# A change to a kernel

A Trainium2 kernel in Tile. Each change is traced through the code before it is run; then its result is given, and at the end why.

## The inputs

From the reference program:

~~~python
D_MODEL = 1024
BATCH = 1
SEQ = 512
DEPTH = 1
N_MEM = 256
NSA_WIDTH = D_MODEL // 2
HG_WIDTH = D_MODEL - NSA_WIDTH
NSA_HEAD_DIM = 64
NSA_HEADS = NSA_WIDTH // NSA_HEAD_DIM
NSA_KV_GROUPS = 2
NSA_HPG = NSA_HEADS // NSA_KV_GROUPS
CMP_BLOCK = 32
CMP_STRIDE = 16
CMP_HIDDEN = 256
SEL_BLOCK = 64
SEL_TOP_N = 16
WINDOW = 512
Q_BLOCK = 128
FORCE_BONUS = 1.0e4
HG_KEY_DIM = 128
HG_VAL_DIM = 128
HG_HEADS = HG_WIDTH // HG_VAL_DIM
HG_CHUNK = 64
XA_HEADS = 4
XA_HEAD_DIM = D_MODEL // XA_HEADS
MOE_GROUPS = 4
MOE_EXPERTS_PER_GROUP = 8
MOE_N_EXPERTS = MOE_GROUPS * MOE_EXPERTS_PER_GROUP
MOE_TOP_K = 2
MOE_D_FF = 512
MOE_BLOCK = 128
DEEPNORM_ALPHA = (2.0 * DEPTH) ** 0.25
DEEPNORM_BETA = (8.0 * DEPTH) ** -0.25
LN_EPS = 1e-5
RMS_EPS = 1e-6
NEG_INF = -1e30
NSA_Q_COLS = NSA_HEADS * NSA_HEAD_DIM
NSA_KV_COLS = NSA_KV_GROUPS * NSA_HEAD_DIM
NSA_GATE_COLS = NSA_HEADS * 3
HG_QF_COLS = HG_HEADS * HG_KEY_DIM
HG_IV_COLS = HG_HEADS * HG_VAL_DIM
~~~

The reference program's inputs, by name, type and shape:

~~~text
x: float32 [1, 512, 1024]
mem: float32 [1, 256, 1024]
w_in: float32 [1, 1024, 3352]
cmp_pe_k: float32 [1, 32, 64]
cmp_pe_v: float32 [1, 32, 64]
cmp_w1_k: float32 [1, 2048, 256]
cmp_w2_k: float32 [1, 256, 64]
cmp_w1_v: float32 [1, 2048, 256]
cmp_w2_v: float32 [1, 256, 64]
nsa_norm_g: float32 [1, 512]
hg_lb_logits: float32 [2, 512]
hg_norm_g: float32 [1, 128]
w_out: float32 [1, 1024, 1024]
ln1_g: float32 [1, 1024]
ln1_b: float32 [1, 1024]
xa_wq: float32 [1, 1024, 1024]
xa_wk: float32 [1, 1024, 1024]
xa_wv: float32 [1, 1024, 1024]
xa_wo: float32 [1, 1024, 1024]
ln2_g: float32 [1, 1024]
ln2_b: float32 [1, 1024]
moe_w_group: float32 [1, 1024, 4]
moe_b_group: float32 [1, 4]
moe_w_expert: float32 [1, 1024, 32]
moe_b_expert: float32 [1, 32]
moe_w_gate: float32 [1, 32, 1024, 512]
moe_w_up: float32 [1, 32, 1024, 512]
moe_w_down: float32 [1, 32, 512, 1024]
ln3_g: float32 [1, 1024]
ln3_b: float32 [1, 1024]
~~~

## The kernel

This version passes the check below. Parts that the changes do not touch are left out, as marked.

~~~python
from contextlib import ExitStack
from itertools import zip_longest
import numpy as np
import concourse.bacc as bacc
import concourse.bass as bass
import concourse.tile as tile
from concourse import mybir
from concourse.bass_utils import run_bass_kernel_spmd
F32 = mybir.dt.float32
F32R = mybir.dt.float32r
BF16 = mybir.dt.bfloat16
I32 = mybir.dt.int32
U8 = mybir.dt.uint8
AF = mybir.ActivationFunctionType
OP = mybir.AluOpType
AX = mybir.AxisListType
P = 128
S = 512
D = 1024
NT = S // P
KD = D // P
NEG = -1e30
ALPHA = 2.0 ** 0.25
LN_EPS = 1e-5
RMS_EPS = 1e-6
NE = 32
FF = 512
RING_B, RING_C = 5, 5
NOWHERE = 65536.0
COUNT = "an expert has 512 tokens at most"
FITS = "a block starts below the number of token-expert pairs, 1024"
def body(ctx, tc, A, out):
    nc = tc.nc
    V, SC, PO, PE, SP = nc.vector, nc.scalar, nc.gpsimd, nc.tensor, nc.sync
    const = ctx.enter_context(tc.tile_pool(name="const", bufs=1))
    lnp = ctx.enter_context(tc.tile_pool(name="lnp", bufs=4))
    psum = ctx.enter_context(tc.tile_pool(name="psum", bufs=1, space=bass.MemoryType.PSUM))
    cA = ctx.enter_context(ExitStack())
    cna = cA.enter_context(tc.tile_pool(name="cna", bufs=1))
    soft = cA.enter_context(tc.tile_pool(name="soft", bufs=2))
    strm = cA.enter_context(tc.tile_pool(name="strm", bufs=3))
    one = cA.enter_context(tc.tile_pool(name="one", bufs=1))
    res = cA.enter_context(tc.tile_pool(name="res", bufs=1))
    cR = ctx.enter_context(ExitStack())
    two = cR.enter_context(tc.tile_pool(name="two", bufs=1, side="right"))
    def slot(tag, name, shape, dt=F32):
        pool = res if tag[0] == "x" else one if tag[0] == "r" else two
        return pool.tile([P] + list(shape), dt, name=name, tag=tag)
    BANKS = {"ps": 4, "pj": 2, "ph": 2}
    turn = [0]
    def bank(name, tag=None):
        if tag is None:
            tag = ("ps", "pj", "ps", "ph", "ps", "pj", "ps", "ph")[turn[0] % 8]
            turn[0] += 1
        return psum.tile([P, 512], F32, name=name, tag=tag, bufs=BANKS[tag])
    def f(ap):
        return ap.bitcast(F32)
    def mm(o, l, r, start, stop):
        PE.matmul(o, l, r, start=start, stop=stop, skip_group_check=True)
    def mm3(o, lh, ll, rh, rl, start, stop):
        mm(o, lh, rh, start, False)
        mm(o, lh, rl, False, False)
        mm(o, ll, rh, False, stop)
    def parts(hi, lo, src, scale=None):
        if scale is None:
            SC.copy(hi, src)
            V.tensor_tensor(lo, src, f(hi), OP.subtract)
        else:
            SC.activation(hi, src, AF.Copy, scale=scale)
            V.scalar_tensor_tensor(lo, src, scale, f(hi), op0=OP.mult, op1=OP.subtract)
    SC.preload_act_table_set("natural_log_exp_and_others")
    xn = [slot(f"r{a}", f"xn{a}", [2, D]) for a in range(2)]
    for i in range(NT):
        (SP if i % 2 == 0 else SC).dma_start(xn[i // 2][:, i % 2, :], A["x"][0, i * P:(i + 1) * P, :])
    jmp = soft.tile([P, P], F32, name="jmp", tag="Pt")
    PO.iota(jmp, pattern=[[1, P]], base=0, channel_multiplier=-1, allow_small_or_imprecise_dtypes=True)
    ident = const.tile([P, P], F32, name="ident")
    V.tensor_scalar(ident, jmp, 0.0, None, op0=OP.is_equal)
    identb = cna.tile([P, P], BF16, name="identb")
    V.tensor_scalar(identb, jmp, 0.0, None, op0=OP.is_equal)
    maskb = cna.tile([P, P], BF16, name="maskb")
    V.tensor_scalar(maskb, jmp, 0.0, NEG, op0=OP.is_gt, op1=OP.mult)
    before = const.tile([P, P], BF16, name="before")
    V.tensor_scalar(before, jmp, 0.0, None, op0=OP.is_gt)
    onesb = const.tile([P, P], BF16, name="onesb")
    PO.memset(onesb, 1.0)
    ones = cna.tile([P, P], F32, name="ones")
    PO.memset(ones, 1.0)
    epsr = const.tile([P, 2], F32, name="epsr")
    PO.memset(epsr[:, 0:1], RMS_EPS)
    PO.memset(epsr[:, 1:2], LN_EPS)
    sm = soft.tile([48, P], F32, name="sm", tag="Pt")
    PO.memset(sm, 0.0)
    SP.dma_start(sm[0:8, :], A["hg_lb_logits"].rearrange("r (h k) -> (r h) k", k=P))
    SP.dma_start(sm[8:12, :], A["nsa_norm_g"].rearrange("o (c p) -> (o c) p", p=P))
    SP.dma_start(sm[12:13, :], A["hg_norm_g"])
    SP.dma_start(sm[16:32, :], A["cmp_pe_k"][0].rearrange("(j r) d -> j (r d)", r=2))
    SP.dma_start(sm[32:48, :], A["cmp_pe_v"][0].rearrange("(j r) d -> j (r d)", r=2))
    win = A["w_in"][0]
    def stream(todo, look=2, place={}, rows=(0, 1), in_order=0, on_dve=0):
        halves = [(n, a) for n in range(len(todo)) for a in range(2)]
        raws = {}
        for n in range(len(halves) + look):
            if n < len(halves):
                t, a = halves[n]
                w = sum(s.shape[1] for s in todo[t])
                raw = cna.tile([P, 4, w], F32, name="raw", tag="raw", bufs=3)
                c = 0
                for s in todo[t]:
                    SP.dma_start(raw[:, :, c:c + s.shape[1]], s[rows[a] * 512:(rows[a] + 1) * 512, :].rearrange("(k p) c -> p k c", p=P))
                    c += s.shape[1]
                raws[n] = raw
            if n >= look:
                raw = raws.pop(n - look)
                if n - look in place:
                    hl = slot(place[n - look], "hl", [2, 4, raw.shape[2]], F32R)
                else:
                    hl = strm.tile([P, 2, 4, raw.shape[2]], F32R, name="hl", tag="hl", bufs=3)
                cp = SC.copy(hl[:, 0], raw)
                if n - look < in_order:
                    tc.keep_in_program_order(cp)
                (V if n - look < on_dve else PO).tensor_tensor(hl[:, 1], raw, f(hl[:, 0]), OP.subtract)
                yield hl
    def proj_parts(ws, rhs, outs):
        for a in range(2):
            w = next(ws)
            for c, o in enumerate(outs):
                cs = slice(c * P, (c + 1) * P)
                for k in range(4):
                    n = 4 * a + k
                    mm3(o, w[:, 0, k, cs], w[:, 1, k, cs], rhs(0, n), rhs(1, n), n == 0, n == KD - 1)
                yield
    def proj_T(ws, rhs, outs):
        for _ in proj_parts(ws, rhs, outs):
            pass
    def proj_N(ws, lhs, outs, ends=None):
        for a in range(2):
            w = next(ws)
            for i, o in enumerate(outs):
                for k in range(4):
                    n = 4 * a + k
                    mm3(o, lhs(0, n, i), lhs(1, n, i), w[:, 0, k, :], w[:, 1, k, :], n == 0 and i % 2 == 0, n == KD - 1)
                if a == 1 and ends:
                    ends(i)
    def halves_of_banks(name, n, tag=None):
        bs = [bank(name, tag) for _ in range(n // 2)]
        return bs, [bs[i // 2][:, (i % 2) * 256:(i % 2) * 256 + 256] for i in range(n)]
    def cols(c, n):
        return win[:, c:c + n]
    c0 = 1304
    CF, CQ, CI, CG = c0 + 512, c0, c0 + 1024, c0 + 1536
    todo = [[cols(512, 256)], [cols(768, 128), cols(1024, 128)], [cols(0, 256)], [cols(256, 256)],
            [cols(896, 128), cols(1152, 128)], [cols(1280, 128)],
            [cols(CF, 256)], [cols(CF + 256, 256)], [cols(CQ, 256)], [cols(CQ + 256, 256)],
            [cols(CI, 256)], [cols(CI + 256, 256)], [cols(CG, 256)], [cols(CG + 256, 256)]]
    ws = stream(todo, in_order=2, on_dve=1)
    xT = [[slot(f"t{2 * r + a}", f"xT{r}{a}", [4, S], F32R) for a in range(2)] for r in range(2)]
    for i in range(NT):
        for a in range(2):
            ps = bank("pst")
            for k in range(4):
                PE.transpose(ps[:, k * P:(k + 1) * P], xn[i // 2][:, i % 2, (4 * a + k) * P:(4 * a + k + 1) * P], ident)
            ts = slice(i * P, (i + 1) * P)
            parts(xT[0][a][:, :, ts], xT[1][a][:, :, ts], ps.rearrange("p (k t) -> p k t", t=P))
    def x_rhs(r, n):
        return xT[r][n // 4][:, n % 4, :]
    def x_lhs(r, n, i):
        return xT[r][n // 4][:, n % 4, i * P:(i + 1) * P]
    CT = slot("r3", "CT", [2, 2, S])
    pk = [bank("psc") for _ in range(2)]
    proj_T(ws, x_rhs, pk)
    for s in range(2):
        for g in range(2):
            a = slice(g * 64, g * 64 + 64)
            SC.copy(CT[0:64, s, g, :], pk[s][a, :])
            V.tensor_copy(CT[64:128, s, g, 0:S - 1], pk[s][a, 1:S])
    KK = [slot(f"k{s}", f"KK{s}", [2, 2, S], F32R) for s in range(2)]
    pk = [bank("psk") for _ in range(2)]
    proj_T(ws, x_rhs, pk)
    for s in range(2):
        for g in range(2):
            a = slice(g * 64, g * 64 + 64)
            for r in range(2):
                b = slice(r * 64, r * 64 + 64)
                parts(KK[s][b, g, 0, :], KK[s][b, g, 1, :], pk[s][a, :])
    ps = bank("pssm")
    PE.transpose(ps[:, 0:48], sm, ident[:48, :48])
    smT = cna.tile([P, 48], F32, name="smT")
# ... lines 189 to 191 left out
    lbt = cna.tile([P, 4, 4], F32, name="lbt")
    l0, l1 = smT[:, 0:4], smT[:, 4:8]
    V.tensor_tensor(lbt[:, 0, :], l0, l1, OP.max)
    V.tensor_tensor(lbt[:, 1, :], l0, lbt[:, 0, :], OP.subtract)
    V.tensor_tensor(lbt[:, 2, :], l1, lbt[:, 0, :], OP.subtract)
    SC.activation(lbt[:, 1:3, :], lbt[:, 1:3, :], AF.Exp)
    V.tensor_tensor(lbt[:, 3, :], lbt[:, 1, :], lbt[:, 2, :], OP.add)
    V.reciprocal(lbt[:, 3, :], lbt[:, 3, :])
    lb = cna.tile([P, 2, 4], F32, name="lb")
    V.tensor_tensor(lb[:, 0, :], lbt[:, 1, :], lbt[:, 3, :], OP.mult)
    V.tensor_scalar(lb[:, 1, :], lb[:, 0, :], -1.0, 1.0, op0=OP.mult, op1=OP.add)
    lm = cna.tile([P, 8, P], U8, name="lm")
    xor = soft.tile([P, 2, P], I32, name="xor", tag="PT", bufs=3)
# ... lines 205 to 207 left out
    xf = soft.tile([P, 2, P], F32, name="xf", tag="PT", bufs=3)
# ... lines 209 to 215 left out
    QS = [slot(f"q{a}", f"QS{a}", [4, S], F32R) for a in range(2)]
    for pc in range(2):
        pq = [bank("psq") for _ in range(2)]
        proj_T(ws, x_rhs, pq)
        for cc in range(2):
            for r in range(2):
                a, b = slice(r * 64, r * 64 + 64), slice(64 - r * 64, 128 - r * 64)
                parts(QS[pc][a, 2 * cc + r, :], QS[pc][b, 2 * cc + r, :], pq[cc][a, :], 0.125)
    w1 = []
    for jq, tg in enumerate(("r0", "r1", "r2", "x1")):
        w1.append(slot(tg, f"w1{jq}", [2, 4, 256]))
        for s, nm in enumerate(("k", "v")):
            tc.keep_in_program_order(SP.dma_start(
                w1[jq][:, s], A[f"cmp_w1_{nm}"][0, jq * 512:(jq + 1) * 512, :].rearrange("(j p) c -> p j c", p=P)))
    VN = slot("r5", "VN", [2, NT * 256])
    CMs = VN[:, 1].rearrange("p (a c) -> p a c", a=2)
    VN = VN[:, 0].rearrange("p (i c) -> p i c", c=256)
    bs, os_ = halves_of_banks("psv", NT)
    proj_N(ws, x_lhs, os_)
    for n in range(2):
        SC.copy(VN[:, 2 * n:2 * n + 2, :], bs[n].rearrange("p (i c) -> p i c", c=256))
    pg = bank("psg")
    proj_T(ws, x_rhs, [pg])
    gT = soft.tile([24, S], F32, name="gT", tag="Pt")
    SC.copy(gT, pg[0:24, :])
    ps = bank("psg2")
    for i in range(NT):
        PE.transpose(ps[:, i * 24:(i + 1) * 24], gT[:, i * P:(i + 1) * P], ident[:24, :24])
    G = cna.tile([P, NT, 24], F32, name="G")
    V.tensor_scalar(G, ps[:, 0:96].rearrange("p (i c) -> p i c", c=24), -80.0, None, op0=OP.max)
    SC.activation(G, G, AF.Exp, scale=-1.0)
    V.tensor_scalar(G, G, 1.0, None, op0=OP.add)
    V.reciprocal(G, G)
# ... lines 249 to 251 left out
    for s in range(2):
        for g in range(2):
            win_v = CT[:, s, g, :].rearrange("p (a b) -> p a b", b=16)
            for jh in range(2):
                src = win_v[:, jh:jh + 31, 0:16:2].rearrange("p i j -> p j i")
                pe_b = peT[s][:, 8 * jh:8 * jh + 8].unsqueeze(2).to_broadcast([P, 8, 31])
                V.tensor_tensor(Bt[s][:, 8 * jh:8 * jh + 8, 32 * g:32 * g + 31], src, pe_b, OP.add)
    psc = bank("pscmp", "ph")
    spare = slot("x0", "cmp", [2048])
    w2 = []
    for s, nm in enumerate(("k", "v")):
# ... lines 263 to 271 left out
    hid = soft.tile([P, 2, 256], F32, name="hid", tag="PT", bufs=3)
# ... lines 273 to 275 left out
    V.tensor_scalar(hu, hu, 0.044715, 1.0, op0=OP.mult, op1=OP.add)
    V.tensor_tensor(hu, hu, hid, OP.mult)
    V.tensor_scalar(hu, hu, -20.0, None, op0=OP.max)
    SC.activation(hu, hu, AF.Exp, scale=-2.0 * float(np.sqrt(2.0 / np.pi)))
    V.tensor_scalar(hu, hu, 1.0, None, op0=OP.add)
    V.reciprocal(hu, hu)
    V.tensor_tensor(hid, hid, hu, OP.mult)
    ps = bank("pshT", "ph")
# ... lines 284 to 290 left out
    ps = bank("pskc", "ph")
    for c in range(2):
        mm(ps[:, 0:64], w2[0][:, c, :], hT[:, c, 0:64], c == 0, c == 1)
    KC = slot("r2", "KC", [2, 8, P], F32R)
# ... lines 295 to 299 left out
    VC = cna.tile([P, 2, 2, P], F32, name="VC")
    PO.memset(VC, 0.0)
    for g in range(2):
        ps = bank("psvc", "ph")
# ... lines 304 to 310 left out
    V.tensor_scalar(cval, cval, 0.0, None, op0=OP.is_ge)
    V.memset(cval[:, :, 31:32], 0.0)
    V.tensor_scalar(cneg, cval, -1.0, -NEG, op0=OP.add, op1=OP.mult)
    CC = slot("r3", "CC", [2, 2, S])
    ScT, PcT = CC[:, 0], CC[:, 1]
    for g in range(2):
        ps = bank("psct", "ph")
# ... lines 318 to 321 left out
    for i in range(NT):
        ps = bank("psc2", "ph")
# ... lines 324 to 326 left out
        st = soft.tile([P, 3, 8], F32, name="sct")
# ... lines 328 to 338 left out
        ps = bank("psc3", "ph")
# ... lines 340 to 344 left out
    ON = slot("x1", "ON", [4, S])
    def nsa_pair(hp, fill=None):
        g = hp // 2
        oT = bank("oT", "ps")
        PTs = {}
        for b in range(2):
            for r in range(2):
                h = 2 * hp + r
                Pt = soft.tile([P, 1280], F32, name="Pt")
                st = soft.tile([P, 3, 4], F32, name="st")
                for i in range(NT):
                    n = (i + 1) * P
                    nn = max(n, 256)
                    ps = bank("pss", "ps")
                    q_ = QS[g][:, h % 4, i * P:(i + 1) * P]
                    mm(ps[:, 0:nn], q_, KK[b][:, g, 0, 0:nn], True, False)
                    mm(ps[:, 0:nn], q_, KK[b][:, g, 1, 0:nn], False, False)
                    mm(ps[:, n - P:n], identb, maskb, False, True)
                    V.tensor_reduce(st[:, 0, i:i + 1], ps[:, 0:n], AX.X, OP.max, negate=True)
                    SC.activation(Pt[:, offp[i]:offp[i] + n], ps[:, 0:n], AF.Exp, bias=st[:, 0, i:i + 1],
                                  accum_out=st[:, 1, i:i + 1])
                if fill:
                    next(fill)
                V.reciprocal(st[:, 2, :], st[:, 1, :])
                V.tensor_tensor(st[:, 2, :], st[:, 2, :], G[:, :, 3 * h + 1 + b], OP.mult)
                for i in range(NT):
                    n = (i + 1) * P
                    V.tensor_scalar(Pt[:, offp[i]:offp[i] + n], Pt[:, offp[i]:offp[i] + n], st[:, 2, i:i + 1], None,
                                    op0=OP.mult)
                PT = soft.tile([P, 1280], F32, name="PT", bufs=3)
                for js in ((0,), (1, 3), (2,)):
                    ps = bank("pspt", "ps")
                    c = 0
                    for j in js:
                        for i in range(j, NT):
                            t = PE.transpose(ps[:, c:c + P], Pt[:, offp[i] + j * P:offp[i] + (j + 1) * P], ident)
                            if fill and i == 0:
                                tc.keep_in_program_order(t)
                            c += P
                    o0 = offt[js[0]]
                    (V.tensor_copy if js[0] == 1 else SC.copy)(PT[:, o0:o0 + c], ps[:, 0:c])
                PTs[r] = PT
                yield
            for j in range(NT):
                for r in range(2):
                    n = (NT - j) * P
                    mm(oT[r * 64:(r + 1) * 64, j * P:S], VN[:, j, b * P + g * 64:b * P + g * 64 + 64],
                       PTs[r][:, offt[j]:offt[j] + n], b == 0 and j == 0, False)
        mm(oT, VC[:, g, hp % 2, :], PcT[:, g, :], False, True)
        SC.copy(ON[:, hp, :], oT)
    Q0 = slot("x0", "Q0", [4, S])
    F_ = slot("r0", "F", [4, S])
    K_ = slot("r1", "K", [4, S])
    def hgrn_f():
        for c in range(2):
            pf = [bank("psf", "pj") for _ in range(2)]
            proj_T(ws, x_rhs, pf)
            hs = slice(2 * c, 2 * c + 2)
            for n in range(2):
                V.tensor_scalar(K_[:, 2 * c + n, :], pf[n], -43.0, None, op0=OP.max)
            SC.activation(K_[:, hs], K_[:, hs], AF.Exp, scale=-1.0)
            SC.activation(K_[:, hs], K_[:, hs], AF.Ln, bias=1.0)
            SC.activation(K_[:, hs], K_[:, hs], AF.Exp, scale=-1.0)
            for n in range(2):
                h = 2 * c + n
                V.tensor_scalar(K_[:, h], K_[:, h], 1.0, lb[:, 1, h:h + 1], op0=OP.min, op1=OP.mult)
                V.tensor_scalar(F_[:, h], K_[:, h], lb[:, 0, h:h + 1], None, op0=OP.add)
                V.tensor_scalar(K_[:, h], K_[:, h], lb[:, 1, h:h + 1], -1.0, op0=OP.subtract, op1=OP.mult)
    def hgrn_q():
        for c in range(2):
            pf = [bank("psq", "pj") for _ in range(2)]
            proj_T(ws, x_rhs, pf)
            for n in range(2):
                SC.copy(Q0[:, 2 * c + n], pf[n])
    HI = slot("r4", "HI", [NT, 512])
    def hgrn_i():
        for c in range(2):
            bs, os_ = halves_of_banks("psi", NT, "pj")
            proj_N(ws, x_lhs, os_)
            for n in range(2):
                SC.copy(HI[:, 2 * n:2 * n + 2, c * 256:(c + 1) * 256], bs[n].rearrange("p (i c) -> p i c", c=256))
    KL = K_
    OH = Q0
    def hgrn_head(h):
        ATT = cna.tile([P, 1280], F32, name="ATT", bufs=2)
        AD = ATT[:, 0:S].rearrange("p (a t) -> p a t", t=P)
        PO.memset(AD, 0.0)
        def level_out(n, lhs, rhs):
            ps = bank("psl", "ph")
            for a in range(4):
                ts = slice(a * P, (a + 1) * P)
                mm(ps[:, ts], lhs[:, ts], rhs[:, ts], a == 0, a == 3)
            V.copy_predicated(AD, lm[:, n, :].unsqueeze(1).to_broadcast([P, 4, P]),
                              ps.rearrange("p (a t) -> p a t", t=P))
        qu, kl, cm = QU[:, h], KL[:, h], F_[:, h]
        CM = CMs[:, h % 2]
        level_out(7, kl, Q0[:, h])
        for n in range(7):
# ... lines 443 to 452 left out
            cm = cn
            yield
        QK = soft.tile([P, 3, P], F32, name="QK", tag="Pt")
        Qx, Kx = QK[:, 0:2], QK[:, 2]
        SC.copy(Qx[:, 0, :], qu[:, 2 * P:3 * P])
        V.tensor_scalar(Qx[:, 1, :], qu[:, 3 * P:4 * P], cm[:, 2:3], None, op0=OP.mult)
        V.tensor_scalar(Kx, kl[:, 0:P], cm[:, 1:2], None, op0=OP.mult)
        qx = Qx.rearrange("p a t -> p (a t)")
        ps = bank("psx", "ph")
        mm(ps[:, 0:P], kl[:, 0:P], qu[:, P:2 * P], True, False)
        mm(ps[:, P:3 * P], Kx, qx, False, False)
        mm(ps[:, 3 * P:4 * P], kl[:, 2 * P:3 * P], qu[:, 3 * P:4 * P], False, True)
        ps2 = bank("psx2", "ph")
        mm(ps2[:, 0:2 * P], kl[:, P:2 * P], qx, True, True)
        SC.copy(ATT[:, 4 * P:8 * P], ps)
        SC.copy(ATT[:, 8 * P:10 * P], ps2[:, 0:2 * P])
        po = bank("pso", "ph")
        for j in range(NT):
            hi = HI[:, j, h * P:(h + 1) * P]
            mm(po[:, j * P:(j + 1) * P], hi, AD[:, j, :], j == 0, False)
            if j < 3:
                c = (4 * P, 8 * P, 7 * P)[j]
                mm(po[:, (j + 1) * P:S], hi, ATT[:, c:c + (3 - j) * P], False, j == 2)
        SC.copy(OH[:, h, :], po)
    QU = slot("r2", "QU", [4, S])
    def nsa(hp):
        for _ in nsa_pair(hp):
            pass
    def hgrn(*heads):
        for _ in zip_longest(*[hgrn_head(h) for h in heads]):
            pass
    nsa(0)
    hgrn_f()
    hgrn_q()
    hgrn_i()
    V.tensor_tensor(QU, Q0, F_, OP.mult)
    nsa(1)
    hgrn(0, 1)
    nsa(2)
    hgrn(2, 3)
    def rms(rr, pr, n):
        SC.activation(rr, pr, AF.Ln, scale=1.0 / n, bias=epsr[:, 0:1])
        SC.activation(rr, rr, AF.Exp, scale=-0.5)
    SQ = slot("r1", "SQ", [4, S])
    RR = slot("r4", "RR", [4, S])
    for h in range(4):
        PO.tensor_tensor(SQ[:, h], OH[:, h], OH[:, h], OP.mult)
        pr = bank("psr2", "ph")
        mm(pr, ones, SQ[:, h], True, True)
        rms(RR[:, h], pr, 128)
        V.scalar_tensor_tensor(OH[:, h, :], OH[:, h, :], hgg, RR[:, h], op0=OP.mult, op1=OP.mult)
    HG = slot("r0", "HG", [4, S])
    sg = slot("t3", "sg", [4, S])
    HH, HL = (slot(f"t{r}", f"HH{r}", [4, S], F32R) for r in range(2))
    def gates():
        for c in range(2):
            pf = [bank("psgt", "pj") for _ in range(2)]
            yield from proj_parts(ws, x_rhs, pf)
            for n in range(2):
                V.tensor_copy(HG[:, 2 * c + n, :], pf[n])
    fill = gates()
    for _ in nsa_pair(3, fill):
        next(fill, None)
    for _ in fill:
        pass
    for _ in ws:
        pass
    NH, NL = (slot(f"q{r}", f"NH{r}", [4, S], F32R) for r in range(2))
    pr = bank("psr")
    for c in range(4):
        sq = soft.tile([P, S], F32, name="sq", tag="PT", bufs=3)
        if c < 3:
            PO.tensor_tensor(sq, ON[:, c], ON[:, c], OP.mult)
        else:
            SC.activation(sq, ON[:, c], AF.Square)
        mm(pr, ones, sq, c == 0, c == 3)
    rr = soft.tile([P, S], F32, name="rr", tag="PT", bufs=3)
    rms(rr, pr, 512)
    for c in range(4):
        V.scalar_tensor_tensor(ON[:, c, :], ON[:, c, :], nsag[:, c:c + 1], rr, op0=OP.mult, op1=OP.mult)
        SC.copy(NH[:, c], ON[:, c])
        V.tensor_tensor(NL[:, c], ON[:, c], f(NH[:, c]), OP.subtract)
    for h in range(0, 4, 2):
        hs = slice(h, h + 2)
        V.tensor_scalar(sg[:, hs], HG[:, hs], -43.0, None, op0=OP.max)
        SC.activation(sg[:, hs], sg[:, hs], AF.Exp, scale=-1.0)
        SC.activation(sg[:, hs], sg[:, hs], AF.Ln, bias=1.0)
        SC.activation(sg[:, hs], sg[:, hs], AF.Exp, scale=-1.0)
        V.tensor_tensor(sg[:, hs], sg[:, hs], HG[:, hs], OP.mult)
        V.tensor_tensor(OH[:, hs], OH[:, hs], sg[:, hs], OP.mult)
        SC.copy(HH[:, hs], OH[:, hs])
        V.tensor_tensor(HL[:, hs], OH[:, hs], f(HH[:, hs]), OP.subtract)
    mix = [[HH, NH], [HL, NL]]
    def bcast_rows(t, names):
        for n, nm in enumerate(names):
            SP.dma_start(t[:, n, :], A[nm].to_broadcast([P, D]))
        return t
    stats = {}
    def statistics(xs, i, c, key, n):
        if (key, i) not in stats:
            stats[key, i] = lnp.tile([P, 4, 6], F32, name="bst")[:, 0:n, :]
        V.bn_stats(stats[key, i][:, c, :], xs)
    def residual(xs, ps, i, c, key):
        V.scalar_tensor_tensor(xs, xs, ALPHA, ps, op0=OP.mult, op1=OP.add)
        statistics(xs, i, c, key, 4)
    def moments(i, key):
        ag = lnp.tile([P, 4], F32, name="bag")
        mean, rs = ag[:, 0:1], ag[:, 2:3]
        V.bn_aggr(ag[:, 0:2], stats[key, i].rearrange("p a b -> p (a b)"))
        V.tensor_scalar(mean, mean, -1.0, None, op0=OP.mult)
        SC.activation(rs, ag[:, 1:2], AF.Ln, bias=epsr[:, 1:2])
        SC.activation(rs, rs, AF.Exp, scale=-0.5)
        return mean, rs, ag[:, 3:4]
    def normalise(xt, mean, rs, shift, gb, spare=False):
        if spare:
            V.tensor_tensor(shift, mean, rs, OP.mult)
            SC.activation(xt, xt, AF.Identity, scale=rs, bias=shift)
            PO.tensor_tensor(xt, xt, gb[:, 0, :], OP.mult)
            PO.tensor_tensor(xt, xt, gb[:, 1, :], OP.add)
        else:
            V.scalar_tensor_tensor(xt, xt, mean, gb[:, 0, :], op0=OP.add, op1=OP.mult)
            V.scalar_tensor_tensor(xt, xt, rs, gb[:, 1, :], op0=OP.mult, op1=OP.add)
    x1 = [slot(f"x{a}", f"x1{a}", [2, D]) for a in range(2)]
    for i in range(NT):
        SP.dma_start(x1[i // 2][:, i % 2, :], A["x"][0, i * P:(i + 1) * P, :])
    gb1 = bcast_rows(slot("r2", "gb1", [2, D]), ("ln1_g", "ln1_b"))
    def wcols(nm):
        return [[A[nm][0][:, c * 256:(c + 1) * 256]] for c in range(4)]
    def tok(x, i):
        return x[i // 2][:, i % 2, :]
    ws = stream(wcols("w_out"), rows=(1, 0))
    for c in range(4):
        bs, os_ = halves_of_banks("psm", NT)
        cs = slice(c * 256, (c + 1) * 256)
        proj_N(ws, lambda r, n, i: mix[r][n // 4][:, n % 4, i * P:(i + 1) * P], os_,
               lambda i: residual(tok(x1, i)[:, cs], os_[i], i, c, 1))
    for _ in ws:
        pass
    for i in range(NT):
        normalise(tok(x1, i), *moments(i, 1), gb1)
    mn = slot("r3", "mn", [2, D])
    for m in range(2):
        SP.dma_start(mn[:, m, :], A["mem"][0, m * P:(m + 1) * P, :])
    mT = [slot(f"r{4 + r}", f"mT{r}", [KD, 256], F32R) for r in range(2)]
    for m in range(2):
        for a in range(2):
            ps = bank("psmt")
            for k in range(4):
                PE.transpose(ps[:, k * P:(k + 1) * P], mn[:, m, (4 * a + k) * P:(4 * a + k + 1) * P], ident)
            ks, ts = slice(4 * a, 4 * a + 4), slice(m * P, (m + 1) * P)
            parts(mT[0][:, ks, ts], mT[1][:, ks, ts], ps.rearrange("p (k t) -> p k t", t=P))
    XV = [slot(f"r{r}", f"XV{r}", [2, D], F32R) for r in range(2)]
    ws = stream(wcols("xa_wv") + wcols("xa_wk") + wcols("xa_wq"))
    for c in range(4):
        bs, os_ = halves_of_banks("psxv", 2)
        proj_N(ws, lambda r, n, m: mT[r][:, n, m * P:(m + 1) * P], os_)
        cs = slice(c * 256, (c + 1) * 256)
        parts(XV[0][:, :, cs], XV[1][:, :, cs], bs[0].rearrange("p (m c) -> p m c", c=256))
    XK = [slot(f"k{r}", f"XK{r}", [KD, 256], F32R) for r in range(2)]
    for c in range(4):
        ps = [bank("psxk") for _ in range(2)]
        proj_T(ws, lambda r, n: mT[r][:, n, :], [p[:, 0:256] for p in ps])
        for n in range(2):
            parts(XK[0][:, 2 * c + n, :], XK[1][:, 2 * c + n, :], ps[n][:, 0:256])
    x1T = [[slot(f"t{2 * r + a}", f"x1T{r}{a}", [4, S], F32R) for a in range(2)] for r in range(2)]
    for i in range(NT):
        for a in range(2):
            ps = bank("pst")
            for k in range(4):
                PE.transpose(ps[:, k * P:(k + 1) * P], tok(x1, i)[:, (4 * a + k) * P:(4 * a + k + 1) * P], ident)
            ts = slice(i * P, (i + 1) * P)
            parts(x1T[0][a][:, :, ts], x1T[1][a][:, :, ts], ps.rearrange("p (k t) -> p k t", t=P))
    XO = []
    for h in range(4):
        XQ = slot(f"q{h % 2}", "XQ", [2, 2, S], F32R)
        pq = [bank("psxq", "pj") for _ in range(2)]
        proj_T(ws, lambda r, n: x1T[r][n // 4][:, n % 4, :], pq)
        for kk in range(2):
            parts(XQ[:, 0, kk, :], XQ[:, 1, kk, :], pq[kk], 1.0 / 16)
        Px = soft.tile([P, 1280], F32, name="Px", tag="Pt")[:, 0:1024].rearrange("p (i m) -> p i m", m=256)
        st = soft.tile([P, 3, 4], F32, name="st")
        for i in range(NT):
            ps = bank("psxs", "ps")
            for kk in range(2):
                n = 2 * h + kk
                ts = slice(i * P, (i + 1) * P)
                mm3(ps[:, 0:256], XQ[:, 0, kk, ts], XQ[:, 1, kk, ts], XK[0][:, n, :], XK[1][:, n, :], kk == 0, kk == 1)
            V.tensor_reduce(st[:, 0, i:i + 1], ps[:, 0:256], AX.X, OP.max, negate=True)
            SC.activation(Px[:, i, :], ps[:, 0:256], AF.Exp, bias=st[:, 0, i:i + 1], accum_out=st[:, 1, i:i + 1])
        V.reciprocal(st[:, 2, :], st[:, 1, :])
        V.tensor_tensor(Px, Px, st[:, 2, :].unsqueeze(2).to_broadcast([P, NT, 256]), OP.mult)
        PXT = [soft.tile([P, 1280], F32R, name=f"PXT{r}", tag="PT", bufs=3)[:, 0:1024].rearrange("p (m t) -> p m t", t=S)
               for r in range(2)]
        for m in range(2):
            ps = bank("psxp", "ph")
            for i in range(NT):
                PE.transpose(ps[:, i * P:(i + 1) * P], Px[:, i, m * P:(m + 1) * P], ident)
            parts(PXT[0][:, m, :], PXT[1][:, m, :], ps)
        xo = slot(f"r{2 + h}", "XO", [2, 2, S], F32R)
        for kk in range(2):
            n = 2 * h + kk
            ps = bank("psxo", "ph")
            for m in range(2):
                cs = slice(n * P, (n + 1) * P)
                mm3(ps, XV[0][:, m, cs], XV[1][:, m, cs], PXT[0][:, m, :], PXT[1][:, m, :], m == 0, m == 1)
            parts(xo[:, 0, kk, :], xo[:, 1, kk, :], ps)
        XO.append(xo)
    for _ in ws:
        pass
    cR.close()
    wsrc = [(e, kind, hf) for e in range(NE) for kind in "gud" for hf in range(2)]
    W = {}
    ringA = ctx.enter_context(tc.tile_pool(name="ringA", bufs=1, side="right", reuse_waits="tile"))
    ring = [(ringA, n) for n in range(8)]
    sent = [0]
    def next_place(shape, name):
        pool, place = ring[sent[0] % len(ring)]
        sent[0] += 1
        return pool.tile([P] + shape, F32, name=name, tag=f"w{place}")
    def pump(n=6):
        for e, kind, hf in wsrc[sent[0]:sent[0] + n]:
            t = next_place([2, D] if kind == "d" else [4, FF], f"w{kind}")
            if kind == "d":
                src = A["moe_w_down"][0, e, hf * 256:(hf + 1) * 256, :]
            else:
                src = A["moe_w_gate" if kind == "g" else "moe_w_up"][0, e, hf * 512:(hf + 1) * 512, :]
            SP.dma_start(t, src.rearrange("(k p) c -> p k c", p=P))
            W[e, kind, hf] = t
    def more(ctx, name, places):
        assert sent[0] == len(ring)
        pool = ctx.enter_context(tc.tile_pool(name=name, bufs=1, reuse_waits="tile"))
        ring.extend((pool, len(ring) + n) for n in range(places))
        pump(places)
    scratch = soft.tile([P, 1280], F32, name="scratch", tag="PT", bufs=3)
    wr = scratch[:, 0:288].rearrange("p (k c) -> p k c", c=36)
    br = scratch[:, 288:324]
    SP.dma_start(wr[:, :, 0:4], A["moe_w_group"][0].rearrange("(k p) c -> p k c", p=P))
    SP.dma_start(wr[:, :, 4:36], A["moe_w_expert"][0].rearrange("(k p) c -> p k c", p=P))
    SP.dma_start(br[:, 0:4], A["moe_b_group"].to_broadcast([P, 4]))
    SP.dma_start(br[:, 4:36], A["moe_b_expert"].to_broadcast([P, 32]))
    gbt = soft.tile([16, P], F32, name="gbt", tag="Pt")
    for n, nm in enumerate(("ln2_g", "ln2_b")):
        SP.dma_start(gbt[8 * n:8 * n + 8, :], A[nm].rearrange("o (k p) -> (o k) p", p=P))
    ps = bank("psgb", "ph")
    PE.transpose(ps[:, 0:16], gbt, ident[:16, :16])
    gcol, sums = scratch[:, 324:340], scratch[:, 340:412]
    V.tensor_copy(gcol, ps[:, 0:16])
    for n in (1, 0):
        t = wr if n == 0 else scratch[:, 412:700].rearrange("p (k c) -> p k c", c=36)
        V.tensor_tensor(t, wr, gcol[:, 8 * n:8 * n + 8].unsqueeze(2).to_broadcast([P, 8, 36]), OP.mult)
        V.tensor_reduce(sums[:, 36 * (1 - n):36 * (2 - n)], t.rearrange("p k c -> p c k"), AX.X, OP.add)
    ps = bank("pssum", "ph")
    mm(ps[:, 0:72], ones, sums, True, True)
    V.tensor_copy(sums, ps[:, 0:72])
    V.tensor_tensor(br, br, sums[:, 0:36], OP.add)
    route = Router(nc, lnp, scratch[:, 412:])
    gb2 = bcast_rows(slot("r0", "gb2", [2, D]), ("ln2_g", "ln2_b"))
    ws = stream(wcols("xa_wo"), place={7: "r1"})
    x2 = x1
    def o_lhs(r, n, i):
        return XO[n // 2][:, r, n % 2, i * P:(i + 1) * P]
    for c in range(2):
        bs, os_ = halves_of_banks("psm", NT)
        cs = slice(c * 256, (c + 1) * 256)
        proj_N(ws, o_lhs, os_, lambda i: residual(tok(x2, i)[:, cs], os_[i], i, c, 2))
    w4 = [next(ws) for _ in range(4)]
    for _ in ws:
        pass
    pump(8)
    x2d = ctx.enter_context(tc.tile_pool(name="x2d", bufs=1, space=bass.MemoryType.DRAM)).tile([S, D], F32, name="x2d")
    pslg = bank("pslg", "ph")
    def logits(i, a):
        xt = soft.tile([P, 1280], F32, name="x2T", tag="Pt")[:, 0:512].rearrange("p (k t) -> p k t", t=P)
        ps = bank("psxt", "pj")
        for k in range(4):
            PE.transpose(ps[:, k * P:(k + 1) * P], tok(x2, i)[:, (4 * a + k) * P:(4 * a + k + 1) * P], ident)
        SC.copy(xt, ps.rearrange("p (k t) -> p k t", t=P))
        for k in range(4):
            mm(pslg[:, i * 36:i * 36 + 36], xt[:, k, :], wr[:, 4 * a + k, :], a == 0 and i == 0 and k == 0, a == 1 and k == 3)
    for i in range(NT):
        logits(i, 0)
    for i in range(NT):
        ps = bank("psm", "ps")
        for c in range(2):
            for k in range(KD):
# ... lines 738 to 746 left out
        V.scalar_tensor_tensor(lg, lg, rs, br, op0=OP.mult, op1=OP.add)
# ... lines 748 to 753 left out
class Router:
    def __init__(self, nc, pool, scratch):
        self.nc = nc
        used = [0]
        def t(n, shape, dt=F32):
            return pool.tile([P] + shape, dt, name=n, bufs=1)
        def s(n):
            used[0] += n
            return scratch[:, used[0] - n:used[0]]
# ... lines 763 to 775 left out
    def __call__(self, i0, i1):
        V, s, k = self.nc.vector, slice(i0, i1), i1 - i0
        def bc(ap, n):
            return ap[:, s].unsqueeze(2).to_broadcast([P, k, n])
        def row(ap, n):
            return ap.unsqueeze(1).to_broadcast([P, k, n])
        def first(vals, mx, n, oh, after=None):
            t = self.tmp[:, s, 0:n]
            V.tensor_tensor(t, vals, bc(mx, n), OP.is_equal)
            V.scalar_tensor_tensor(t, t, -float(n), row(self.io[:, 0:n], n), op0=OP.mult, op1=OP.add)
            V.tensor_reduce(self.idx[:, s], t, AX.X, OP.min)
            V.tensor_tensor(oh[:, s], row(self.ion[n], n), bc(self.idx, n), OP.is_equal)
            if after is not None:
                V.tensor_tensor(after, row(self.ion[n], n), bc(self.idx, n), OP.is_gt)
# ... lines 790 to 803 left out
def moe(ctx, tc, A, out, x2, x2d, env):
    nc = tc.nc
    V, SC, PO, PE, SP = nc.vector, nc.scalar, nc.gpsimd, nc.tensor, nc.sync
    bank, ident, before, onesb, f = (env[k] for k in ("bank", "ident", "before", "onesb", "f"))
    tok, mm, pump, W, route, epsr = (env[k] for k in ("tok", "mm", "pump", "W", "route", "epsr"))
    env["more"](ctx, "ringB", RING_B)
    mc = ctx.enter_context(tc.tile_pool(name="mc", bufs=1, reuse_waits="tile"))
    XG = mc.tile([P, KD, 1088], F32, name="XG")
    regs = mc.tile([1, 4, 32], I32, name="regs")
    row = mc.tile([P, 2, NT], I32, name="row")
    cnt = mc.tile([P, 2, 32], F32, name="cnt")
    to = mc.tile([64, NE], I32, name="to")
    base = mc.tile([P, 8], F32, name="base")
    weight = mc.tile([P, 2, NT], F32, name="weight")
    ms = ctx.enter_context(tc.tile_pool(name="ms", bufs=1, reuse_waits="tile"))
    cG = ExitStack()
    gp = cG.enter_context(tc.tile_pool(name="gp", bufs=1, reuse_waits="tile"))
    c128 = gp.tile([P, 9], F32, name="c128")
    PO.iota(c128, pattern=[[P, 9]], base=0, channel_multiplier=0, allow_small_or_imprecise_dtypes=True)
    ios = gp.tile([P, P], BF16, name="ios")
    PO.iota(ios, pattern=[[1, P]], base=0, channel_multiplier=0, allow_small_or_imprecise_dtypes=True)
    tid = gp.tile([P, NT, 2], BF16, name="tid")
# ... lines 826 to 829 left out
    psr = bank("psr", "ph")
# ... lines 831 to 840 left out
    pos = gp.tile([P, 2, NT, 32], F32, name="pos")
    d = gp.tile([P, 2, NT], F32, name="d")
    V.tensor_tensor(pos, oh, psr[:, 0:128].rearrange("p (i e) -> p i e", e=32).unsqueeze(1).to_broadcast([P, 2, NT, 32]), OP.mult)
    V.tensor_reduce(d, pos, AX.X, OP.add)
    ge = gp.tile([P, 9, 2 * NT], F32, name="ge")
    V.tensor_tensor(ge, d.rearrange("p n i -> p (n i)").unsqueeze(1).to_broadcast([P, 9, 2 * NT]),
                    c128.unsqueeze(2).to_broadcast([P, 9, 2 * NT]), OP.is_ge)
    sl = gp.tile([P, 2 * NT], F32, name="sl")
# ... lines 849 to 851 left out
    ohs = gp.tile([P, 2 * NT, P], BF16, name="ohs")
    tc_ = gp.tile([P, 2 * NT, 8, 2], BF16, name="tc")
    ps = bank("psid", "ph")
# ... lines 855 to 861 left out
    idx = gp.tile([P, 8], I32, name="idx")
    t2 = gp.tile([P, 8, 2], F32, name="t2")
# ... lines 864 to 866 left out
    for c in range(8):
        xg = gp.tile([P, D], F32, name="xg", bufs=8)
# ... lines 869 to 879 left out
    bi = gp.tile([P, 8], I32, name="bi")
    PO.iota(bi, pattern=[[64, 8]], base=0, channel_multiplier=1)
    V.tensor_copy(base, bi)
    tf = gp.tile([64, 2, NE], F32, name="tf")
# ... lines 884 to 887 left out
    def bc(ap, n):
        return ap.unsqueeze(2).to_broadcast([P, NT, n])
    gs, gw, ex = (gp.tile([P, NT], F32, name=f"r{n}") for n in range(3))
# ... lines 891 to 898 left out
    V.tensor_scalar(w1, ex, 1.0, None, op0=OP.add)
# ... lines 900 to 904 left out
    yd = ctx.enter_context(tc.tile_pool(name="yd", bufs=1, space=bass.MemoryType.DRAM)).tile([2 * S, D], F32, name="yd")
    scattered = []
    def scatter(Y, idx):
        t = PO.indirect_dma_start(out=yd, out_offset=bass.IndirectOffsetOnAxis(ap=idx, axis=0), in_=Y, in_offset=None,
                                  bounds_check=2 * S - 1, oob_is_err=False)
        for o in scattered:
            tc.declare_no_dep(t.ins, o, reason="rows of other slots")
        scattered.append(t.ins)
    def gate_up(e, xe, hs, M):
        w = 1024 * M // P
        C = [slice(q * M, q * M + M) for q in range(P // M)]
        ps = bank("psgu", "pj")
# ... lines 917 to 923 left out
        hs = hs[P - 2 * M:P, :]
        SC.activation(hs, gate, AF.Silu)
        V.tensor_tensor(hs, hs, up, OP.mult)
    def down(e, hs, hT, Y, idx, M):
        w = 1024 * M // P
        o = P - 2 * M
# ... lines 930 to 934 left out
        ps = bank("psy", "ph")
# ... lines 936 to 943 left out
    def results():
        return ms.tile([P, D], F32, name="Y", bufs=3)
    def later(tag):
        return ms.tile([P, 512], F32, name=tag)
    def reg(n, e, top, **kw):
        return nc.values_load(regs[0:1, n, e:e + 1], min_val=0, max_val=top, skip_runtime_bounds_check_because=FITS, **kw)
    def at(off, n):
        if isinstance(off, int):
            return slice(off, off + n)
        return bass.ds(nc.s_assert_within(off, 0, 1088 - n, skip_runtime_bounds_check_because=FITS), n)
    def rows(e, b):
        bs = ms.tile([P, 2], F32, name="bs")
        if isinstance(b, int):
            V.tensor_copy(bs[:, 0:1], base[:, b + 1:b + 2])
        else:
            V.tensor_copy(bs[:, 0:1], base[:, bass.ds(nc.s_assert_within(b + 1, 1, 7, skip_runtime_bounds_check_because=COUNT), 1)])
        V.tensor_tensor(bs[:, 1:2], cnt[:, 0, e:e + 1], bs[:, 0:1], OP.is_le)
        V.tensor_tensor(bs[:, 0:1], cnt[:, 1, e:e + 1], bs[:, 0:1], OP.add)
        idx = ms.tile([P, 1], I32, name="idx", bufs=4)
        V.scalar_tensor_tensor(idx, bs[:, 1:2], NOWHERE, bs[:, 0:1], op0=OP.mult, op1=OP.add)
        return idx
    def gather(xe, off, n):
        V.tensor_copy(xe, XG[:, :, at(off, n)])
        return xe
    def later_block(e, off, b, Y, M):
        t = later("oh")
        xe = gather(later("ox")[:, 0:KD * M].rearrange("p (k t) -> p k t", t=M), off + (b * 64 + 64), M)
        gate_up(e, xe, t[:, 0:256], M)
        down(e, t[:, 0:256], t[:, 256:512], Y, rows(e, b), M)
    def later_blocks(e):
        last = reg(2, e, 2)
        with tc.If(last > 0):
            off, full = reg(0, e, 1024), reg(1, e, 6)
            y = ms.tile([P, D], F32, name="oy")
# ... lines 978 to 986 left out
    def by_size(n, do, *args):
        with tc.If(n > 0) as large:
            do(*args, 64)
        with large.Else():
            do(*args, 32)
    def slots(e):
        xe = ms.tile([P, KD, 64], F32, name="xe")
        return gather(xe, reg(0, e, 1024, engines=[mybir.EngineType.DVE]) if e else 0, 64)
    xe = slots(0)
    for e in range(NE):
        n = reg(3, e, 1)
        hs, hT = (ms.tile([P, 256], F32, name=t) for t in ("hs", "hT"))
# ... lines 999 to 1003 left out
        if e % 2 == 0:
            Y = results()
        by_size(n, down, e, hs, hT, Y[e % 2 * 64:e % 2 * 64 + 64, :], to[:, e:e + 1])
        pump(2)
    place = env["next_place"]
# ... lines 1009 to 1017 left out
    for i in range(NT):
        xt = tok(x3, i)
        st = ms.tile([P, 4], F32, name="st", bufs=4)
# ... lines 1021 to 1026 left out
        SC.activation(xt, xt, AF.Identity, bias=mean)
        PO.tensor_tensor(xt, xt, gb3[:, 0, :], OP.mult)
        SC.activation(var, var, AF.Sqrt, scale=1.0 / D, bias=epsr[:, 1:2])
# ... lines 1030 to 1032 left out
def count_blocks(V, pool, regs, cnt):
    c, first = cnt[0:1, 0], cnt[0:1, 1]
    V.tensor_copy(regs[:, 0, :], first)
    ov = pool.tile([1, 4, 32], F32, name="ov")
    full, left, last, more32 = (ov[:, n] for n in range(4))
    V.tensor_scalar(full, c, 128.5, None, op0=OP.is_ge)
# ... lines 1039 to 1041 left out
    V.tensor_scalar(last, left, 64.5, None, op0=OP.is_ge)
    V.scalar_tensor_tensor(last, left, 96.5, last, op0=OP.is_ge, op1=OP.add)
    V.tensor_scalar(more32, c, 32.5, None, op0=OP.is_ge)
    for n, o in enumerate((full, last, more32)):
        V.tensor_copy(regs[:, 1 + n, :], o)
ARGS = ["x", "mem", "w_in", "cmp_pe_k", "cmp_pe_v", "cmp_w1_k", "cmp_w2_k", "cmp_w1_v", "cmp_w2_v", "nsa_norm_g",
# ... lines 1048 to 1050 left out
def build(nc, shapes):
    aps = {n: nc.dram_tensor(f"in_{n}_dram", shapes[n], F32, kind="ExternalInput").ap() for n in ARGS}
    o = nc.dram_tensor("out_0_dram", (1, S, D), F32, kind="ExternalOutput").ap()
    with tile.TileContext(nc) as tc, ExitStack() as ctx:
        pass
        body(ctx, tc, aps, o)
def kernel(**inputs):
    arrays = {n: np.ascontiguousarray(inputs[n]) for n in ARGS}
    nc = bacc.Bacc("TRN2", target_bir_lowering=False, num_devices=1)
    build(nc, {n: a.shape for n, a in arrays.items()})
    r = run_bass_kernel_spmd(nc, [{f"in_{n}_dram": a for n, a in arrays.items()}], core_ids=[0])
    return r.results[0]["out_0_dram"]
~~~

## The check

Each version is built for the chip and then run in the instruction-level simulator with its race detector on. The run must end, and the outputs must be finite and agree with the reference within bounds. A version can fail by a data race, a semaphore race, a deadlock, NaN or inf, wrong values, a read of memory that it has not written, or a refusal by the build. The simulator fills memory that was never written with NaN and refuses most reads of bytes that still belong to an earlier tile. Tile gives a tile its slot at its first write; tiles of one tag take their slots in the order in which the code first writes them, while other ready work may be reordered; a deadlock over slots is found when the kernel is built.

## Change 1, to the kernel above

~~~diff
--- before.py
+++ after.py
@@ -26,6 +26,7 @@
 NE = 32
 FF = 512
 RING_B, RING_C = 5, 5
+EARLY, FILLS = 6, (1, 1, 2, 2)
 NOWHERE = 65536.0
 COUNT = "an expert has 512 tokens at most"
 FITS = "a block starts below the number of token-expert pairs, 1024"
@@ -97,8 +98,8 @@
     SP.dma_start(sm[16:32, :], A["cmp_pe_k"][0].rearrange("(j r) d -> j (r d)", r=2))
     SP.dma_start(sm[32:48, :], A["cmp_pe_v"][0].rearrange("(j r) d -> j (r d)", r=2))
     win = A["w_in"][0]
-    def stream(todo, look=2, place={}, rows=(0, 1), in_order=0, on_dve=0):
-        halves = [(n, a) for n in range(len(todo)) for a in range(2)]
+    def stream(todo, look=2, place={}, halves=None, in_order=0, on_dve=0):
+        halves = halves or [(n, a) for n in range(len(todo)) for a in range(2)]
         raws = {}
         for n in range(len(halves) + look):
             if n < len(halves):
@@ -107,7 +108,7 @@
                 raw = cna.tile([P, 4, w], F32, name="raw", tag="raw", bufs=3)
                 c = 0
                 for s in todo[t]:
-                    SP.dma_start(raw[:, :, c:c + s.shape[1]], s[rows[a] * 512:(rows[a] + 1) * 512, :].rearrange("(k p) c -> p k c", p=P))
+                    SP.dma_start(raw[:, :, c:c + s.shape[1]], s[a * 512:(a + 1) * 512, :].rearrange("(k p) c -> p k c", p=P))
                     c += s.shape[1]
                 raws[n] = raw
             if n >= look:
@@ -489,6 +490,17 @@
     nsa(1)
     hgrn(0, 1)
     nsa(2)
+    HG = slot("q0", "HG", [4, S])
+    SG = slot("t3", "SG", [4, S])
+    def gates():
+        for c in range(2):
+            pf = [bank("psgt", "pj") for _ in range(2)]
+            yield from proj_parts(ws, x_rhs, pf)
+            for n in range(2):
+                V.tensor_copy(HG[:, 2 * c + n, :], pf[n])
+    fill = gates()
+    for _ in range(EARLY):
+        next(fill)
     hgrn(2, 3)
     def rms(rr, pr, n):
         SC.activation(rr, pr, AF.Ln, scale=1.0 / n, bias=epsr[:, 0:1])
@@ -501,24 +513,56 @@
         mm(pr, ones, SQ[:, h], True, True)
         rms(RR[:, h], pr, 128)
         V.scalar_tensor_tensor(OH[:, h, :], OH[:, h, :], hgg, RR[:, h], op0=OP.mult, op1=OP.mult)
-    HG = slot("r0", "HG", [4, S])
-    sg = slot("t3", "sg", [4, S])
-    HH, HL = (slot(f"t{r}", f"HH{r}", [4, S], F32R) for r in range(2))
-    def gates():
+    HH, HL, NH = (slot(f"t{r}", f"mix{r}", [4, S], F32R) for r in range(3))
+    NL = slot("q1", "NL", [4, S], F32R)
+    def wcols(nm):
+        return [[A[nm][0][:, c * 256:(c + 1) * 256]] for c in range(4)]
+    def gated():
+        for h in range(0, 4, 2):
+            hs = slice(h, h + 2)
+            V.tensor_scalar(SG[:, hs], HG[:, hs], -43.0, None, op0=OP.max)
+            SC.activation(SG[:, hs], SG[:, hs], AF.Exp, scale=-1.0)
+            SC.activation(SG[:, hs], SG[:, hs], AF.Ln, bias=1.0)
+            SC.activation(SG[:, hs], SG[:, hs], AF.Exp, scale=-1.0)
+            V.tensor_tensor(SG[:, hs], SG[:, hs], HG[:, hs], OP.mult)
+            V.tensor_tensor(OH[:, hs], OH[:, hs], SG[:, hs], OP.mult)
+            SC.copy(HH[:, hs], OH[:, hs])
+            V.tensor_tensor(HL[:, hs], OH[:, hs], f(HH[:, hs]), OP.subtract)
+    wo_ = stream(wcols("w_out"), halves=[(0, 1), (1, 1), (0, 0), (1, 0), (2, 1), (2, 0), (3, 1), (3, 0)])
+    om = {}
+    def out_half(c, hi, lo, first, ends=None):
+        w = next(wo_)
+        if first:
+            om[c] = halves_of_banks("psm", NT, ("pj", "ph", None, None)[c])[1]
+        for i, o in enumerate(om[c]):
+            ts = slice(i * P, (i + 1) * P)
+            for k in range(4):
+                mm3(o, hi[:, k, ts], lo[:, k, ts], w[:, 0, k, :], w[:, 1, k, :], first and k == 0 and i % 2 == 0,
+                    not first and k == 3)
+            if ends:
+                ends(i)
+            yield
+    def fills():
+        n = 0
+        for _ in fill:
+            n += 1
+            yield
+        gated()
+        for _ in ws:
+            pass
         for c in range(2):
-            pf = [bank("psgt", "pj") for _ in range(2)]
-            yield from proj_parts(ws, x_rhs, pf)
-            for n in range(2):
-                V.tensor_copy(HG[:, 2 * c + n, :], pf[n])
-    fill = gates()
-    for _ in nsa_pair(3, fill):
-        next(fill, None)
-    for _ in fill:
+            yield from out_half(c, HH, HL, True)
+    fl = fills()
+    def steps():
+        for n in FILLS:
+            for _ in range(n):
+                next(fl)
+            yield
+    for _ in nsa_pair(3, steps()):
         pass
-    for _ in ws:
+    for _ in fl:
         pass
-    NH, NL = (slot(f"q{r}", f"NH{r}", [4, S], F32R) for r in range(2))
-    pr = bank("psr")
+    pr = bank("psr", "ps")
     for c in range(4):
         sq = soft.tile([P, S], F32, name="sq", tag="PT", bufs=3)
         if c < 3:
@@ -532,17 +576,6 @@
         V.scalar_tensor_tensor(ON[:, c, :], ON[:, c, :], nsag[:, c:c + 1], rr, op0=OP.mult, op1=OP.mult)
         SC.copy(NH[:, c], ON[:, c])
         V.tensor_tensor(NL[:, c], ON[:, c], f(NH[:, c]), OP.subtract)
-    for h in range(0, 4, 2):
-        hs = slice(h, h + 2)
-        V.tensor_scalar(sg[:, hs], HG[:, hs], -43.0, None, op0=OP.max)
-        SC.activation(sg[:, hs], sg[:, hs], AF.Exp, scale=-1.0)
-        SC.activation(sg[:, hs], sg[:, hs], AF.Ln, bias=1.0)
-        SC.activation(sg[:, hs], sg[:, hs], AF.Exp, scale=-1.0)
-        V.tensor_tensor(sg[:, hs], sg[:, hs], HG[:, hs], OP.mult)
-        V.tensor_tensor(OH[:, hs], OH[:, hs], sg[:, hs], OP.mult)
-        SC.copy(HH[:, hs], OH[:, hs])
-        V.tensor_tensor(HL[:, hs], OH[:, hs], f(HH[:, hs]), OP.subtract)
-    mix = [[HH, NH], [HL, NL]]
     def bcast_rows(t, names):
         for n, nm in enumerate(names):
             SP.dma_start(t[:, n, :], A[nm].to_broadcast([P, D]))
@@ -576,17 +609,14 @@
     for i in range(NT):
         SP.dma_start(x1[i // 2][:, i % 2, :], A["x"][0, i * P:(i + 1) * P, :])
     gb1 = bcast_rows(slot("r2", "gb1", [2, D]), ("ln1_g", "ln1_b"))
-    def wcols(nm):
-        return [[A[nm][0][:, c * 256:(c + 1) * 256]] for c in range(4)]
     def tok(x, i):
         return x[i // 2][:, i % 2, :]
-    ws = stream(wcols("w_out"), rows=(1, 0))
-    for c in range(4):
-        bs, os_ = halves_of_banks("psm", NT)
+    for c, half in ((0, 0), (1, 0), (2, 1), (2, 0), (3, 1), (3, 0)):
         cs = slice(c * 256, (c + 1) * 256)
-        proj_N(ws, lambda r, n, i: mix[r][n // 4][:, n % 4, i * P:(i + 1) * P], os_,
-               lambda i: residual(tok(x1, i)[:, cs], os_[i], i, c, 1))
-    for _ in ws:
+        for _ in out_half(c, *((HH, HL, True) if half else (NH, NL, False)),
+                          None if half else lambda i: residual(tok(x1, i)[:, cs], om[c][i], i, c, 1)):
+            pass
+    for _ in wo_:
         pass
     for i in range(NT):
         normalise(tok(x1, i), *moments(i, 1), gb1)
~~~

### Trace

1. The hunks, in the diff's order.
   - Constants `EARLY, FILLS = 6, (1, 1, 2, 2)`.
   - `stream`: `rows` becomes `halves`, and the DMA rows become `a * 512`. It touches tags `raw` (3 slots) and `hl` (3).
   - After `nsa(2)`: `HG` moves from tag r0 to q0, `SG` goes to t3, and `gates()` is advanced six times before `hgrn(2, 3)`. It touches the two `pj` banks.
   - After the head norms: `HH`, `HL`, `NH` go to t0, t1, t2 and `NL` to q1. `gated`, `wo_`, `out_half`, `fills` and `steps` are new. `psm` uses `pj` for c=0 and `ph` for c=1. `psr` is pinned to `ps`.
   - The old gating block and `mix` are removed.
   - The w_out loop becomes six `out_half` calls, and `wcols` is defined earlier.

2. `stream`. Is any caller left with `rows`? The only one was `stream(wcols("w_out"), rows=(1, 0))`, which is removed. The default `halves or [...]` gives the same list as before, and `rows` was (0, 1) by default, so `a * 512` equals the old address. `place={7: "r1"}` is still keyed by position. With eight halves and look 2 the loop makes ten trips and yields eight times. Raw tiles: n=0, 1 and 2 are loaded before the first is converted, so three slots suffice. This closes.

3. Generator counts. `proj_parts` yields once per (a, output), so a call with two outputs yields 4 times and `gates` 8. `EARLY` takes 6: c=0 whole, then c=1 a=0 for both outputs. The c=0 copies into `HG[:, 0:2]` are issued when trip 5 resumes. Two yields remain. `fills` yields 2 for these, then `out_half` 4 + 4, making 10. `nsa_pair` calls `next(fill)` once per (b, r), four times, and `steps` yields four times, consuming 1+1+2+2 = 6. No `next(fl)` runs out, so no StopIteration becomes an error inside the generator. `for _ in fl` takes the other four yields, which are `out_half(1)`.

4. What each step issues. Step 1: gates c=1 a=1 output 0. Step 2: output 1. Step 3: the first `next` issues the last `HG` copies, `gated()` and the drain of `ws`, then the first weights and i=0 of c=0; the second issues i=1. Step 4: i=2 and 3. Does `ws` still name the first stream at this point? The next assignment to it is `ws = stream(wcols("xa_wv") + ...)`, after all of this, so the closure sees the right one. Stream 1 has 28 halves, and gates' last take is the 28th.

5. Tag q0. Who last reads `QS[0]`? `q_ = QS[g][:, h % 4, ...]` with g = hp // 2, so only hp 0 and 1. `HG` is first written after `nsa(2)` in program order. hp 2 and 3 read `QS[1]`, tag q1, and `NL` is first written after `nsa_pair(3)`. Both are 4·512·4 = 8192 bytes, as was QS. The later user of q0 is `XQ`, h=0, whose write follows `gated`'s reads of `HG`. No early overwrite.

6. Tags t0 to t3. `xT` occupies all four, and its last readers are the gates' matmuls through `x_rhs`. The first write to t3 is `V.tensor_scalar(SG[:, hs], HG[:, hs], ...)` and to t0 `SC.copy(HH...)`, both traced after fill is exhausted. `NH` in t2 is later still. Tile makes the new tile wait for all accessors of the old one. `SG` is fully written before it is read: each hs half is written by `tensor_scalar` first. `HG[:, 2:4]` is copied by the tail of `gates` before `gated`. All of HG has a writer.

7. `pj` banks. The c=1 `psgt` pair stays open over `hgrn(2, 3)`. Does anything there ask for `pj`? The printed lines of `hgrn_head` ask for `psl`, `psx`, `psx2`, `pso`, all `ph`. Lines 443 to 452 are left out, and no request can be assigned to them. `psr2` is `ph`, and `nsa_pair` uses only `ps`. The open sums keep their bits, since no other start lands in these banks. The copies `V.tensor_copy(HG[:, 2 * c + n, :], pf[n])` precede c=0's `psm` in the trace, so both slots come free.

8. Could `psm` hold banks that block something else? c=0 keeps both `pj` and c=1 both `ph` from the fills until their residuals. Requests in between are nsa's `ps`, and `pr = bank("psr", "ps")`. Unpinned, `psr` could have drawn a held tag; the pin closes that. oT, psr and the others share four `ps` slots: oT is copied by `SC.copy(ON...)` before psr is written. The calls then run (0,0), (1,0) with residuals, and only then c=2 asks by turn. Two successive turns always give one `ps` and one `pj` or `ph`, all free by then. c=3 asks after c=2's residuals. Every holder's last access precedes the next request in program order, so no slot cycle exists.

9. Does the shifted `turn` counter hurt later? Five turns fewer are taken (psr 1, psm 4). Later turn-chosen uses take one or two consecutive banks. `pslg` holds one of two `ph`, and its companions printed are `pj` and `ps`. Nothing depends on the phase.

10. Weight pairing. `wo_` order is (0,1),(1,1),(0,0),(1,0),(2,1),(2,0),(3,1),(3,0). Consumers: `out_half(0)`, `out_half(1)` with HH; then NH c=0, NH c=1, HH c=2, NH c=2, HH c=3, NH c=3. Half 1 is rows 512 to 1023. The old code used rows (1, 0) with `mix[r][0]` = HH, the same pairing, and NH with rows 0 to 511. Each k uses `hi[:, k, ts]` with `w[:, 0, k, :]`, contraction block k of that half. Correct.

11. Accumulation flags. Start is `first and k == 0 and i % 2 == 0`: i=0 clears the bank, and i=1, in columns 256 to 511, finds its bits clear and overwrites. The Trainium skill (PSUM) states that `first_mm` clears the whole 2 KiB bank over the written quadrants and that a later group in disjoint columns overwrites, so the order i=0 then i=1 matters. That order is the trace order in `out_half`, and matmuls complete in program order. Could Tile swap the two? Two TensorE accesses to one bank keep queue order. The second half has `first` false throughout and adds where the bits are set; long waiting does not alter them. Stop comes at k == 3 of the second half. No stale sum.

12. The residual lambda. `cs`, `c` and `om[c][i]` are bound late, but each generator is exhausted inside its own iteration. Statistics columns c = 0 to 3 are filled for every i before `moments`. `x1` tiles take tags x0 and x1 (OH and ON); their last reads, in `gated` and in the NH/NL lines, come earlier in the trace, and the loads wait. `gb1` in r2 follows QU's last use.

13. Neighbours and legality. `gated` has the removed block's instructions with the same operands; Exp and Ln stay in the one preloaded set. OH is final before it, from the head-norm loop. `HH`/`NH` are written as F32R by ScalarE copies and `HL`/`NL` by VectorE, as fp32r matmuls need. GpSimd touches no PSUM. Residual reads on VectorE share a bank with PE writes for i+1, and Tile orders pairs of two engines per bank. The old loop's waits are regenerated from accesses, since no manual semaphores exist.

14. The kept transposes, `tc.keep_in_program_order(t)` for `fill and i == 0`, still apply in hp=3. If they sit behind fill matmuls, those wait on `gated`, whose inputs are HG, OH and earlier PE work, none of it after the transpose. No cycle follows.

15. Weighing. No fault was found. The riskiest new access is c=0's `psm` in the two `pj` banks, opened inside `nsa_pair(3)` and held past it, after the gates' pair was held across `hgrn(2, 3)`. It is closed by the `HG` copies preceding it and by `bank("psr", "ps")`. The remaining doubt is the unseen part of `hgrn_head`. The forecast is that the version passes.

Verdict before the run: it passes the check (chance of passing: 87 in 100).

### Result

The version passed the check.

## Why change 1 passed

A near version deadlocked:

~~~text
DeadlockException: Deadlock detected!
Tile x11_2903 (needed by I-2906, InstDMACopy from kernel.py::611) is waiting for a slot of tag 'x1' of pool 'res' (bufs=1); all of that tag's slots are held by ON_871.
Tile sq_2884 (needed by I-2885, InstActivation from kernel.py::572) is waiting for a slot of tag 'PT' of pool 'soft' (bufs=3); all of that tag's slots are held by sq_2875, sq_2878, sq_2881.
Tile psr_2874 (needed by I-2877, InstMatmult from kernel.py::60) is waiting for a slot of tag 'pj' of pool 'psum' (bufs=2); all of that tag's slots are held by psm_2500, psm_2501.
[cut]
~~~

From that version to this one:

~~~diff
--- before.py
+++ after.py
@@ -530,9 +530,9 @@
             V.tensor_tensor(HL[:, hs], OH[:, hs], f(HH[:, hs]), OP.subtract)
     wo_ = stream(wcols("w_out"), halves=[(0, 1), (1, 1), (0, 0), (1, 0), (2, 1), (2, 0), (3, 1), (3, 0)])
-    om = [halves_of_banks("psm", NT, ("pj", "ph", None, None)[c])[1] if c < 2 else None for c in range(4)]
+    om = {}
     def out_half(c, hi, lo, first, ends=None):
         w = next(wo_)
-        if om[c] is None:
-            om[c] = halves_of_banks("psm", NT)[1]
+        if first:
+            om[c] = halves_of_banks("psm", NT, ("pj", "ph", None, None)[c])[1]
         for i, o in enumerate(om[c]):
             ts = slice(i * P, (i + 1) * P)
@@ -554,5 +554,4 @@
             yield from out_half(c, HH, HL, True)
     fl = fills()
-    STEPS = iter(FILLS)
     def steps():
         for n in FILLS:
@@ -564,5 +563,5 @@
     for _ in fl:
         pass
-    pr = bank("psr")
+    pr = bank("psr", "ps")
     for c in range(4):
         sq = soft.tile([P, S], F32, name="sq", tag="PT", bufs=3)
~~~

The place most likely to break is the bank of `psr`. Rule, from the message and the code: a tile waits while its tag's slots are all held, and a cycle of such waits is a deadlock. Both `pj` slots are opened for c=0's `psm` inside `nsa_pair(3)`. They stay held until `residual`, which needs `NH`, `NL` and `x1`. `NH` and `NL` come from `ON` after `rms(rr, pr, 512)`, so they need `psr`.

`pr = bank("psr", "ps")` keeps `psr` off `pj`, and the four `ps` slots are used by `nsa_pair(3)`, which finishes with them.

The near version had `pr = bank("psr")`. The printed unpinned calls before it number 21 (`pst` 8, `psc` 2, `psk` 2, `pssm` 1, `psq` 4, `psv` 2, `psg` and `psg2` 1 each). 21 % 8 = 5 gives `pj`, if the left-out lines take no turn. The message confirms it: `psr_2874` waits on `pj`, held by `psm_2500` and `psm_2501`. The fourth square, `sq_2884`, waits for `PT` slots whose three squares feed the blocked sum. `x11_2903` waits for `ON_871`, still needed by the normalisation. Tile found this while building, so nothing reached a chip.

The trace in hindsight. The forecast was right. Step 8 decided it: c=0 holds both `pj` slots until the residuals, and "the pin closes that" is what the near run shows. It did not follow the chain from `psr` through `rr` and `NH` back to the residual, nor count which tag the turn would give. Recounted: 10 yields in `fills`, 6 taken and 4 left; 28 halves in the first stream; five fewer turns (`psr` 1, `psm` 4); 8192 bytes in q0. Step 7 rested on left-out lines of `hgrn_head`; the pass settles that no slot deadlock arises there, since such a deadlock is found when the kernel is built.

To carry over. When accumulators are opened early and held across other work, check that every PSUM tile needed to produce their last operands draws a tag they do not fill, including tiles whose tag comes from a rotating counter.
